# A change to a kernel

A Trainium2 kernel in raw Bass. Each change is traced through the code before it is run; then its result is given, and at the end why.

## The inputs

From the reference program:

~~~python
D_MODEL = 2048
BATCH = 1
SEQ = 256
DEPTH = 1
SGU_WIDTH = D_MODEL // 2
SGU_CHUNK = 128
SGU_GROUPS = 8
SGU_GROUP_DIM = SGU_WIDTH // SGU_GROUPS
HY_WIDTH = D_MODEL // 2
HY_ORDER = 2
HY_SHORT = 3
HY_EMB = 33
HY_BANDS = (HY_EMB - 1) // 2
HY_FILTER_HIDDEN = 64
HY_DIRS = 2
HY_DECAY_TARGET = 1e-2
HY_FAST_DECAY = 0.3
HY_SLOW_DECAY = 1.5
HY_FILTER_INIT_SCALE = 0.05
N_BRANCHES = 2
D_FF = 4 * D_MODEL
IN_WIDTH = 2 * SGU_WIDTH + (HY_ORDER + 1) * HY_WIDTH + N_BRANCHES * D_MODEL
N_MOD = 6
DEEPNORM_ALPHA = (2.0 * DEPTH) ** 0.25
DEEPNORM_BETA = (8.0 * DEPTH) ** -0.25
LN_EPS = 1e-5
DEPTH_2 = 2
PLE_DIM = 256
POOL_EXPAND = 2
E_POOL = POOL_EXPAND * D_MODEL
POOL_WINDOWS = (2, 4, 8, 16)
N_POOL_GROUPS = len(POOL_WINDOWS)
G_POOL = E_POOL // N_POOL_GROUPS
N_HEADS = D_MODEL // 128
Q_RANK = 512
KV_RANK = 512
NOPE_DIM = 128
ROPE_DIM = 64
V_DIM = 128
QK_DIM = NOPE_DIM + ROPE_DIM
E_MLA = N_HEADS * V_DIM
ROPE_THETA = 10000.0
Q_BLOCK = 128
NEG_INF = -1e30
def setup_inputs(seed=0):
    out = dict(first_inputs(seed))
    for name, value in second_inputs(seed + 1).items():
        if name != "x":
            out[name + "_2"] = value
    return out
def setup_inputs(seed=0):
    import zlib
    import numpy as np
    out = dict(_drawn_inputs(seed))
    spreads = {}
    factors = {'b_ada': 4.589,
     'b_in': 8.0,
     'sgu_ln_g': 8.0,
     'sgu_ln_b': 8.0,
     'sgu_b': 8.0,
     'hy_conv_b': 8.0,
     'hy_w1': 5.372,
     'hy_b1': 8.0,
     'hy_w2': 4.528,
     'hy_b2': 8.0,
     'hy_freq': 8.0,
     'hy_w3': 4.513,
     'b_o': 4.278,
     'b_m1': 8.0,
     'b_m2': 3.976,
     'post_norm_2': 2.74,
     'pool_scale_2': 3.306,
     'mla_q_norm_2': 5.577,
     'mla_kv_norm_2': 3.804,
     'ple_norm_2': 23.172}
    for name, (base, spread) in spreads.items():
        noise = np.random.default_rng([zlib.crc32(name.encode()), seed]).standard_normal(out[name].shape)
        drawn = base * np.exp(spread * noise) if base else spread * noise
        out[name] = __import__('jax').numpy.asarray(drawn.astype(out[name].dtype))
    for name, factor in factors.items():
        out[name] = (out[name] * factor).astype(out[name].dtype)
    return out
~~~

## The kernel

This version passes the check below. Parts that the changes do not touch are left out, as marked.

~~~python
from contextlib import ExitStack
import math
import numpy as np
import concourse.bass as bass
from concourse import mybir
from concourse.alu_op_type import AluOpType as ALU
F32 = mybir.dt.float32
F32R = mybir.dt.float32r
I32 = mybir.dt.int32
ACT = mybir.ActivationFunctionType
AX = mybir.AxisListType
ds = bass.ds
P = 128
S = 256
D = 2048
KT = D // P
W1 = D // 2
FF = 4 * D
CH = 512
# ... lines 20 to 26 left out
NOPE, ROPE, VD = 128, 64, 128
# ... lines 28 to 30 left out
HID = 64
# ... lines 32 to 39 left out
def tables():
# ... lines 41 to 44 left out
    tokens = np.concatenate([np.arange(0, S, 2), np.arange(1, S, 2)])
# ... lines 46 to 84 left out
        self.columns = False
# ... lines 86 to 123 left out
def rounds(eng, stage, body, last=False):
    n = stage.rounds
    end = n - 1 if last else n
# ... lines 127 to 132 left out
def block_kernel(nc, a, out):
    ctx = ExitStack()
    ST = stages()
# ... lines 136 to 138 left out
    def at(name, kb, shape, dt=F32):
        return nc.alloc_sbuf_tensor_at(name, [P, *shape], dt, offset=16512 + int(kb * KB))
# ... lines 141 to 143 left out
    res = at("res", 64, [2, D])
# ... lines 145 to 154 left out
    w3 = at("w3", 148, [4 * W1])
    w3_sum = at("w3_sum", 120, [2 * W1])
    feats = at("feats", 164, [S])
    w1 = at("w1", 165, [HID])
    w2 = at("w2", 165.25, [HID])
    hid_arg = at("hid_arg", 166, [S])
# ... lines 161 to 243 left out
    ident = at("ident", 202, [P])
# ... lines 245 to 269 left out
    lat_ss = at("lat_ss", 206.875, [3, 4])
    sm_max = at("sm_max", 206.75, [4, 2])
# ... lines 272 to 277 stand in the diff
    fm_ps = [ps[:, 4 + 2 * g:6 + 2 * g, :].rearrange("p a (b s) -> p (a b) s", s=S) for g in range(2)]
    xT_ps = [ps[:, 2 * g:2 + 2 * g, :].rearrange("p a (b s) -> p (a b) s", s=S) for g in range(2)]
# ... lines 280 to 285 left out
    half_used = sem("half_used")
# ... lines 287 to 297 left out
    hidden_in = sem("hidden_in")
    w3_in = sem("w3_in")
    matrices_in = sem("matrices_in")
    tables_in = sem("tables_in")
    sgu_turned = sem("sgu_turned")
    x_loaded = sem("x_loaded")
# ... lines 304 to 313 left out
    filt_mm = sem("filt_mm")
    filt_win = sem("filt_win")
    w3_ready = sem("w3_ready")
# ... lines 317 to 326 left out
    spec_stored = [sem(f"spec_stored{i}") for i in range(4)]
# ... lines 328 to 415 left out
    ADA_COLS = [0, 1, 3, 2, 4, 5]
# ... lines 417 to 420 left out
    def chunk_end(st, i, c):
        pattern = "".join(f + r for f, r in st.chunks[:c + 1])
        return st.half(i, pattern.rindex("w")) + 2
    def end(st):
        return chunk_end(st, st.rounds - 1, len(st.chunks) - 1)
# ... lines 426 to 429 left out
    def wait_spectra(eng):
        for slot in range(4):
            eng.wait_ge(spec_stored[slot], 16)
# ... lines 433 to 438 left out
    def first_half(q, c, half):
        return ST["first"].half(0, group_weights(q, c)) + half + 1
    def spec_bank(it, m):
        return 4 + 2 * m if it < 2 else 6
# ... lines 443 to 454 left out
    def cols(c):
        return slice(c * CH, (c + 1) * CH)
    def wait_chunk(eng, st, c, t):
        if c < 3:
            eng.wait_ge(half_used, chunk_end(st, c if st.rounds > 1 else 0, c if st.rounds == 1 else 0))
        elif t == 0:
            eng.wait_ge(first_done, 1 + [ST[name] for name in WIDE].index(st))
        else:
            eng.wait_ge(half_used, end(st))
    @block.sync
    def _(sync):
# ... lines 466 to 486 left out
        def by_chunk(w, q, col, kts=4, width=CH):
            return w.rearrange("(k p) n -> p k n", p=P)[:, kts * q:kts * (q + 1), ds(col, width)]
        w_ada = a["w_ada"][0].rearrange("(k p) n -> p k n", p=P)
        def ada(n, block_n):
            col = ADA_COLS[block_n] * D
# ... lines 492 to 617 left out
        for n in range(6):
            heads, part = (slice(8 * n, 8 * n + 8), slice(NOPE, QK)) if n < 2 else \
                (slice(4 * n - 8, 4 * n - 4), slice(0, NOPE))
            load(ST["w_uq"], 0, n, tuple(w_uq[:, k, heads, part] for k in range(4)))
        for n in range(8):
            heads, part = slice(n // 2 * 4, n // 2 * 4 + 4), slice(n % 2 * NOPE, n % 2 * NOPE + VD)
# ... lines 624 to 630 left out
        for c in range(3):
            sync.wait_ge(res_ready, RES_GATE[1] + c + 1)
            sync.dma_start(rows_out[:, :, cols(c)], res[:, :, cols(c)]).then_inc(out_stored, 16)
        for t in range(2):
            sync.wait_ge(res_ready, RES_GATE[1] + 4 + t)
            sync.dma_start(rows_out[:, t, cols(3)], res[:, t, cols(3)]).then_inc(out_stored, 16)
        sync.wait_ge(out_stored, 80)
    @block.gpsimd
    def _(pool):
        steps = [0]
        def then(ins):
            steps[0] += 1
            ins.then_inc(g_step, 1)
            pool.wait_ge(g_step, steps[0])
# ... lines 645 to 649 left out
        def start_acc(b):
# ... lines 651 to 653 left out
            col = ADA_COLS[b] * D
            pool.dma_start(buf[0:1, :], a["b_ada"][:, col:col + D]).then_inc(acc_ready[ADA_ACC[b]], 16)
        matrices = [
            (window[:], a["k_window"].rearrange("(t p) n -> p t n", p=P)),
            (dft[:, 0:2], a["k_dft"][0:2].rearrange("m (t p) n -> p m t n", p=P)),
# ... lines 659 to 673 stand in the diff
            b, o = n // 2, n % 2
            pool.dma_start(spec[:].rearrange("p a n -> p (a n)"), spec_dram[o, b]).then_inc(spec_in, 16)
# ... lines 676 to 703 left out
        pool.wait_ge(half_used, end(ST["mix"]))
        pool.wait_ge(mix_ready, 4)
        pool.dma_start(res[:], a["x"][0].rearrange("(t p) n -> p t n", p=P)).then_inc(x_again, 16)
        pool.wait_ge(normed_ready, 2)
        start_acc(5)
        def load_ln(c):
            for n, name in enumerate(("ln1_g", "ln1_b", "b_m2")):
                pool.dma_start(lnp[c % 2][:, n], a[name][0, cols(c)].partition_broadcast(P)).then_inc(ln_in[c % 2], 16)
# ... lines 712 to 718 left out
        pool.wait_ge(half_used, end(ST["m2"]))
# ... lines 720 to 726 left out
        pool.wait_ge(half_used, end(ST["pool_g"]))
        pool.dma_start(post_g[0][:], a["post_norm_2"][0].partition_broadcast(P)).then_inc(post_in[0], 16)
        pool.wait_ge(half_used, end(ST["gate0"]))
# ... lines 730 to 736 left out
    def _(pe):
        mm = nc.tensor.matmul
        def products(st, i, j, half, kt, hi, lo, banks, first, last, tiles=(0, 1)):
            slot = st.half_slot(j, half)
            pe.wait_ge(lo_split, st.half(i, j) + half + 1)
            for c in range(2):
# ... lines 743 to 745 left out
                for t in tiles:
                    bank = banks(c, t)
# ... lines 748 to 752 left out
            if 1 in tiles:
                ins.then_inc(half_used, 1)
# ... lines 755 to 826 left out
        def chunk_fm(st, i, c, m):
# ... lines 828 to 830 left out
            for kind in "".join(st.chunks[c]):
                if kind == "w":
                    for half in range(2):
                        slot = st.half_slot(j, half)
                        pe.wait_ge(lo_split, st.half(i, j) + half + 1)
                        for e in range(2):
                            k = kt + e
                            for ct in range(4):
                                wh, wl = (w[slot][:, e * CH + ct * P:e * CH + (ct + 1) * P] for w in (w_hi, w_lo))
                                to = ps[:, 2 * (m % 2) + ct // 2, ct % 2 * S:(ct % 2 + 1) * S]
                                mm(to, wl, x_hi[:, k, :], start=k == 0 and ct % 2 == 0, stop=False,
                                   skip_group_check=True)
                                mm(to, wh, x_hi[:, k, :], start=False, stop=False, skip_group_check=True)
                                ins = mm(to, wh, x_lo[:, k, :], start=False, stop=k == KT - 1,
                                         skip_group_check=True)
                        ins.then_inc(half_used, 1)
                        kt += 2
                j += 1
        def turn(g, src, q, slot=None):
# ... lines 850 to 852 left out
            for k in range(4):
                for t in range(2):
                    ins = nc.tensor.transpose(fm_ps[slot][:, k, t * P:(t + 1) * P],
                                              src[:, t, (4 * q + k) * P:(4 * q + k + 1) * P], ident[:])
            ins.then_inc(fm_full, 1)
        def turn_heads(g, q):
            pe.wait_ge(fm_empty, g - 1)
            for k in range(4):
                for t in range(2):
                    ins = nc.tensor.transpose(fm_ps[g % 2][:, k, t * P:(t + 1) * P],
                                              o_tm[:, 4 * q + k, t, :], ident[:])
            ins.then_inc(fm_full, 1)
        def ada_sum(b, bank):
            pe.wait_ge(ada_added, 16 * (b + 1))
            for k in range(KT):
                ins = mm(ps[:, bank, k:k + 1], acc[ADA_ACC[b]][:, k * P:(k + 1) * P], ones[:, 0:1],
                         start=True, stop=True)
            ins.then_inc(ada_summed, 1)
        pe.wait_ge(ident_in, 16)
# ... lines 872 to 877 stand in the diff
        def turn_vectors():
            pe.wait_ge(vectors_in, 16 * N_VECTORS)
            nc.tensor.transpose(ps[:, 3, 0:P], rows_a[:], ident[:])
            nc.tensor.transpose(ps[:, 3, P:2 * P], rows_b[:], ident[:])
            nc.tensor.transpose(ps[:, 3, 3 * P:3 * P + 120], rows_c[0:120, :], ident[0:120, 0:120])
            nc.tensor.transpose(ps[:, 3, 264:328], rows_d[0:64, :], ident[0:64, 0:64])
            pe.wait_ge(pos_ready, 1)
# ... lines 885 to 891 stand in the diff
            for k in range(4):
                for t in range(2):
                    ins = nc.tensor.transpose(xT_ps[q % 2][:, k, t * P:(t + 1) * P],
                                              res[:, t, (4 * q + k) * P:(4 * q + k + 1) * P], ident[:])
            ins.then_inc(fm_full, 1)
        def filter_product(it, d):
            o, c = it // 2, it % 2
            if it == 1:
                pe.wait_ge(spec_copied, 1 + d)
            elif it > 1:
# ... lines 902 to 909 stand in the diff
            for f in range(2):
                for t in range(2):
                    ins = mm(ps[:, spec_bank(it, m) + f, :], dft[:, m, t, f * P:(f + 1) * P],
                             (h_sum, h_dif)[m][:, t, :], start=t == 0, stop=t == 1)
            ins.then_inc(spec_mm, 1)
        def group_sum(q):
# ... lines 916 to 922 left out
            for n in range(8):
                ins = mm(ps[:, sum_bank(q), n:n + 1], group_acc[q % 2][:, n * P:(n + 1) * P], ones[:, 0:1],
# ... lines 925 to 927 left out
        def group_half(q, c, half, first=None, last=None):
            pe.wait_ge(fm_lo if half else h_lo, q + 1)
            products(st, 0, group_weights(q, c), half, 4 * q + 2 * half, x_hi, x_lo, pair(c),
                     q == 0 and half == 0 if first is None else first, q == 3 and half == 1 if last is None else last)
        def group_unit(q, c, first=None, last=None):
            group_half(q, c, 0, first, False if last is not None else None)
# ... lines 934 to 947 stand in the diff
        turn_x(1)
        spectrum(1, 0)
        turn_x(2)
# ... lines 951 to 959 stand in the diff
        group_half(0, 1, 1)
        group_half(0, 2, 0)
        spectrum(2, 1)
        group_half(0, 2, 1)
# ... lines 964 to 966 left out
        group_unit(1, 0)
        spectrum(3, 0)
        group_half(1, 1, 0)
        filter_product(3, 1)
        group_half(1, 1, 1)
        group_half(1, 2, 0)
        spectrum(3, 1)
        group_half(1, 2, 1)
        group_sum(2)
        for c in range(3):
            group_unit(2, c)
        group_unit(0, 3, True, True)
        group_sum(3)
        pe.wait_ge(mod_group, 4)
        group_unit(1, 3, True, False)
        for c in range(3):
            group_unit(3, c)
        st = ST["in_vu"]
        for n, j in enumerate(j for j, kind in enumerate(st.pattern) if kind == "w"):
            for half in range(2):
                products(st, 0, j, half, 4 * (2 + n) + 2 * half, x_hi, x_lo, pair(3), False, n + half == 2)
        st = ST["in_h"]
# ... lines 989 to 995 stand in the diff
                                                  ident[:])
                    ins.then_inc(sgu_turned, 1)
        pe.wait_ge(sgu_wT_out, 1)
        pe.wait_ge(vn_ready, 2)
        for t in range(2):
            for g in range(8):
                ins = mm(ps[:, 4 + 2 * t + g // 4, (g % 4) * P:(g % 4 + 1) * P], sgu_wT[:, g],
# ... lines 1003 to 1010 left out
        def turn_signal(n):
# ... lines 1012 to 1019 left out
            for t in range(2):
                for ct in range(4):
                    ins = nc.tensor.transpose(ps[:, 6 + t, ct * P:(ct + 1) * P], hy[b][:, 0, ct, t:S:2], ident[:])
            ins.then_inc(tm_full, 1)
        def forward(n):
# ... lines 1025 to 1030 left out
            for m in range(2):
                for t in range(2):
                    bank = ps[:, 4 + 2 * m + t, :]
                    mm(bank, dft_hi[:, m, t, 0:P], hy_lo[:, t, :], start=True, stop=False)
                    mm(bank, dft_hi[:, m, t, 0:P], hy_hi[:, t, :], start=False, stop=False)
                    ins = mm(bank, dft_lo[:, m, t, 0:P], hy_hi[:, t, :], start=False, stop=True)
            ins.then_inc(hy_f, 1)
        def inverse(n):
            pe.wait_ge(hy_split, 2 * n + 2)
            for ct in range(4):
                part = slice(ct * P, (ct + 1) * P)
                bank = ps[:, 4 + ct // 2, ct % 2 * S:(ct % 2 + 1) * S]
# ... lines 1043 to 1164 left out
        for layer in range(2):
# ... lines 1166 to 1198 left out
        for half in range(2):
            pe.wait_ge(lo_split, st.half(0, 0) + half + 1)
            slot = st.half_slot(0, half)
            for q in range(8):
                wh, wl = (w[slot][:, q * ROPE:(q + 1) * ROPE] for w in (w_hi, w_lo))
                k = 8 * half + q
                bank = ps[0:ROPE, 0, 0:S]
# ... lines 1206 to 1208 left out
            ins.then_inc(half_used, 1)
        def head_columns(st, n, m, hi, lo):
            for half in range(2):
# ... lines 1212 to 1221 left out
                ins.then_inc(half_used, 1)
# ... lines 1223 to 1250 left out
        def head_score(h):
# ... lines 1252 to 1256 left out
            for t in range(2):
                keys = slice(0, (t + 1) * P)
                bank = ps[:, 5, t * P:(2 * t + 1) * P]
# ... lines 1260 to 1269 left out
        def head_value(h):
# ... lines 1271 to 1280 left out
            mm(ps[:, 7, P:2 * P], pt[:, 2], v[:, 1], start=False, stop=True).then_inc(o_mm, 1)
# ... lines 1282 to 1332 left out
    def _(act):
        steps = [0]
        def then(ins):
            steps[0] += 1
            ins.then_inc(s_step, 1)
            act.wait_ge(s_step, steps[0])
# ... lines 1339 to 1341 left out
        def round_half(st, i, j, half):
# ... lines 1343 to 1345 left out
            if not isinstance(h, int) or h >= SLOTS:
                act.wait_ge(half_used, h - (SLOTS - 1))
            n = st.size // 2
            nc.scalar.copy(by_ktile(st, w_hi[st.half_slot(j, half)][:, 0:n]), raw_half(st, j, half)).then_inc(hi_split, 1)
        def run_at(st, i, hooks):
            n = 0
            for j, kind in enumerate(st.pattern):
                for half in range(2 if kind == "w" else 0):
                    if n in hooks:
                        hooks[n]()
                    round_half(st, i, j, half)
                    n += 1
            if n in hooks:
                hooks[n]()
        def run(st, i, hook, before=None, tail=None):
# ... lines 1361 to 1376 left out
        def direct(g, hi, scale=None, slot=None):
            act.wait_ge(fm_full, g + 1)
            bank = fm_ps[g % 2 if slot is None else slot]
            if scale is None:
                ins = nc.scalar.copy(hi, bank)
            else:
                for k in range(4):
                    ins = nc.scalar.activation(hi[:, k], bank[:, k], ACT.Copy, scale=scale[:, k:k + 1])
            ins.then_inc(direct_hi, 1)
        def direct_affine(g, q, scale, bias):
# ... lines 1387 to 1389 left out
            for k in range(2):
                n = 4 * q + k
                ins = nc.scalar.activation(y_fm[q % 2][:, k], fm_ps[g % 2][:, k], ACT.Identity, scale=scale[:, n:n + 1],
# ... lines 1393 to 1397 left out
        def affine(scale, bias, q):
            def read(k, o, i):
                n = 4 * q + k
                if bias is None:
                    return nc.scalar.activation(o, i, ACT.Copy, scale=scale[:, n:n + 1])
                return nc.scalar.activation(o, i, ACT.Identity, scale=scale[:, n:n + 1], bias=bias[:, n:n + 1])
            return read
        def rows(name):
# ... lines 1406 to 1414 stand in the diff
            (rows_a[96:128, :], rows("ple_norm_2")), (pos_i[0:2, :], rows("positions_2")),
            (rows_b[0:32, :], rows("pool_scale_2")), (rows_b[32:36, :], rows("mla_q_norm_2")),
# ... lines 1417 to 1419 left out
            (rows_c[0:24, :], rows("b_in")[2 * W1 // P:5 * W1 // P]),
# ... lines 1421 to 1424 left out
        ]
        assert len(vectors) == N_VECTORS
# ... lines 1427 to 1433 stand in the diff
        nc.scalar.activation(sig_c[:], ps[:, 4, 0:KT], ACT.Sigmoid).then_inc(c_sig, 1)
        act.wait_ge(rows_zeroed, 1)
        for dst, src in vectors[0:4]:
# ... lines 1437 to 1442 stand in the diff
        def x_turned(q):
            act.wait_ge(fm_full, q + 1)
            nc.scalar.copy(xT[:, 4 * q:4 * q + 4, :], xT_ps[q % 2]).then_inc(fm_empty, 1)
        def spectrum_out(it, m):
            act.wait_ge(spec_mm, 2 * it + m + 1)
            bank = spec_bank(it, m)
            nc.scalar.copy(spec_out[it][:, 2 * m:2 * m + 2], ps[:, bank:bank + 2, :]).then_inc(spec_copied, 1)
        def spectrum_store(it):
            act.wait_ge(spec_copied, 2 * it + 2)
            act.dma_start(spec_dram[it // 2, it % 2], spec_out[it][:].rearrange("p a n -> p (a n)")) \
                .then_inc(spec_stored[it], 16)
        def group_hi(q, half):
# ... lines 1455 to 1457 left out
            for k in (2 * half, 2 * half + 1):
                n = 4 * q + k
                ins = nc.scalar.activation(y_fm[q % 2][:, k], xT[:, n], ACT.Identity, scale=mod[:, 1, n:n + 1],
# ... lines 1461 to 1463 left out
            part = slice(2 * half, 2 * half + 2)
            nc.scalar.copy(x_hi[:, 4 * q + 2 * half:4 * q + 2 * half + 2], y_fm[q % 2][:, part]) \
                .then_inc(fm_hi if half else h_hi, 1)
        st = ST["first"]
# ... lines 1468 to 1475 stand in the diff
        x_turned(2)
# ... lines 1477 to 1484 stand in the diff
        spectrum_out(2, 1)
        group_hi(1, 0)
        group_hi(1, 1)
        group_round(1, 1)
        group_round(1, 2)
        spectrum_out(3, 0)
        group_round(2, 0)
# ... lines 1492 to 1494 left out
        for q, c in ((2, 1), (2, 2), (0, 3)):
            group_round(q, c)
        act.wait_ge(half_used, first_half(0, 3, 1))
        nc.scalar.copy(part_u[:], ps[:, 6:8, :]).then_inc(part_kept, 1)
        group_round(1, 3)
        group_hi(3, 0)
        group_hi(3, 1)
        for c in range(3):
            group_round(3, c)
        def gelu(n):
            act.wait_ge(pair_empty, n + 1)
            part = vu[:, n // 2, :, (n % 2) * CH:(n % 2 + 1) * CH]
            nc.scalar.activation(part, part, ACT.Gelu).then_inc(gelu_done, 1)
# ... lines 1508 to 1511 left out
        def round_dft(m):
            act.wait_ge(fm_lo, 4)
            if m:
# ... lines 1515 to 1522 stand in the diff
        def conv_center(n):
            act.wait_ge(half_used, chunk_end(ST["in_h"], n // 2, n % 2) if n < 4 else chunk_end(ST["in_h2"], 0, n - 4))
            act.wait_ge(pair_empty, 4 + n)
            if n >= 2:
                act.wait_ge(conv_done, n - 1)
            if n == 0:
                act.wait_ge(fm_full, 4)
                wait_spectra(act)
            z = z_fm[n % 2]
            for ct in range(4):
                ins = nc.scalar.activation(z[:, ct], ps[:, 2 * (n % 2) + ct // 2, ct % 2 * S:(ct % 2 + 1) * S],
                                           ACT.Identity, bias=conv_column("z", n, ct))
            ins.then_inc(pair_empty, 1)
            act.wait_ge(pair_empty, 5 + n)
            for ct in range(4):
                ins = nc.scalar.activation(hy[n // 3][:, n % 3, ct], z[:, ct], ACT.Identity,
                                           scale=conv_column("w", n, ct, 1), bias=conv_column("b", n, ct))
            ins.then_inc(z_fm_ready, 1)
        def sgu_std(i, c):
# ... lines 1542 to 1551 stand in the diff
                nc.scalar.activation(rstd[:, 0], rstd[:, 0], ACT.Sqrt).then_inc(std_ready, 1)
        st = ST["in_h"]
# ... lines 1554 to 1686 left out
        def pool_sigmoid(i, c):
            n = i * 2 + c
            act.wait_ge(half_used, chunk_end(ST["pool_g"], i, 2 * c + 1))
# ... lines 1690 to 1693 left out
            for t in range(2):
                ins = nc.scalar.activation(pool_gate[:, t], ps[:, 2 + t, :], ACT.Sigmoid,
                                           scale=rms[:, RMS_X2, 2, t:t + 1])
# ... lines 1697 to 1727 left out
        def proj_copy(layer, n):
# ... lines 1729 to 1731 left out
            act.wait_ge(half_used, st.half(0, n // 2) + n % 2 + 1)
            nc.scalar.copy(proj[layer][:, :, cols(n)], ps[:, 2 * (m % 2):2 * (m % 2) + 2, :]).then_inc(pair_empty, 1)
# ... lines 1734 to 1738 left out
        def gate_sigmoid(layer, c, tiles=(0, 1)):
# ... lines 1740 to 1744 left out
            else:
                act.wait_ge(half_used, chunk_end(st, c, 0))
            if c >= 2:
                act.wait_ge(res_ready, RES_GATE[layer] + c - 1)
            for t in tiles:
                ins = nc.scalar.activation(gate_sig_tm[c % 2][:, t], pair_bank(m, t), ACT.Sigmoid,
                                           scale=rms[:, RMS_H[layer], 2, t:t + 1])
# ... lines 1752 to 1782 left out
        def rope_sines():
            act.wait_ge(angles, 1)
            for table in (rope_cos, rope_sin):
                nc.scalar.activation(table[:], table[:], ACT.Sin).then_inc(sines, 1)
# ... lines 1787 to 1815 left out
        def tokens_out(st, n, m, to, c):
            act.wait_ge(half_used, chunk_end(st, 0, n))
            nc.scalar.copy(to[:, :, cols(c)], ps[:, 2 * (m % 2):2 * (m % 2) + 2, :]).then_inc(pair_empty, 1)
        def heads_out(st, n, m, to, c):
            act.wait_ge(half_used, chunk_end(st, 0, n))
# ... lines 1821 to 1869 left out
        def mla_sigmoid(c):
            st, m = ST["mla_g"], 103 + c
            act.wait_ge(half_used, chunk_end(st, 0, c))
            if c:
                act.wait_ge(o_gated, c)
            for t in range(2):
                ins = nc.scalar.activation(mla_sig[c][:, t], pair_bank(m, t), ACT.Sigmoid,
                                           scale=rms[:, RMS_H2, 2, t:t + 1])
# ... lines 1878 to 1898 left out
    def _(dve):
        steps = [0]
        tt, tsc, stt = nc.vector.tensor_tensor, nc.vector.tensor_scalar, nc.vector.scalar_tensor_tensor
        def then(ins):
            steps[0] += 1
            ins.then_inc(v_step, 1)
            dve.wait_ge(v_step, steps[0])
# ... lines 1906 to 1914 left out
        def run_at(st, i, hooks, ada=None):
            n = n_a = 0
            for j, kind in enumerate(st.pattern):
                if kind == "a":
                    block_n, kk = ada(i, n_a)
                    add_ada(st, i, j, block_n, kk)
                    n_a += 1
                for half in range(2 if kind == "w" else 0):
                    if n in hooks:
                        hooks[n]()
                    rest_half(st, i, j, half)
                    n += 1
            if n in hooks:
                hooks[n]()
        def add_ada(st, i, j, block_n, kk):
# ... lines 1930 to 1936 left out
            stt(out=buf[:], in0=raw[st.slot(j)][:], scalar=cond[:, ds(kk, 1)], in1=buf[:], op0=ALU.mult,
                op1=ALU.add).then_inc(ada_added, 1)
# ... lines 1939 to 1957 left out
        def direct_rest(g, d, hi, lo, scale=None):
            dve.wait_ge(direct_hi, d + 1)
            bank = fm_ps[g % 2]
            if scale is None:
                ins = tt(lo, bank, hi.bitcast(F32), ALU.subtract)
            else:
                for k in range(4):
                    ins = stt(out=lo[:, k], in0=bank[:, k], scalar=scale[:, k:k + 1], in1=hi[:, k].bitcast(F32),
# ... lines 1966 to 1973 left out
        def vectors_turned():
            dve.wait_ge(setup_tr, 1)
            nc.vector.tensor_copy(pos[:], ps[:, 3, 2 * P:2 * P + 2])
            nc.vector.tensor_copy(fm_a[:], ps[:, 3, 0:P])
            nc.vector.tensor_copy(fm_c[:], ps[:, 3, 3 * P:3 * P + 120])
            nc.vector.tensor_copy(fm_d[:], ps[:, 3, 264:296])
            nc.vector.tensor_copy(fm_e[:, 0], ps[:, 3, 296:296 + KT])
            tsc(fm_e[:, 1], ps[:, 3, 296 + KT:328], 1.0, None, ALU.add)
            nc.vector.tensor_copy(fm_b[:], ps[:, 3, P:2 * P]).then_inc(vectors_out, 1)
            dve.wait_ge(vectors_out, 1)
        def sine_arg(buf, n, k):
            then(tsc(n, buf, INV_2PI, MAGIC, ALU.mult, ALU.add))
            then(tsc(n, n, MAGIC, None, ALU.subtract))
            for c in TWO_PI:
                then(stt(out=buf, in0=n, scalar=-c, in1=buf, op0=ALU.mult, op1=ALU.add))
# ... lines 1989 to 1994 stand in the diff
            sine_arg(hid_arg[0:HID, :], hid_n[0:HID, :], layer).then_inc(hid_red, 1)
        def filter_part(it, d):
            dve.wait_ge(filt_mm, 2 * it + d + 1)
            if it:
                dve.wait_ge(spec_mm, 2 * it + d - 1)
# ... lines 2000 to 2008 stand in the diff
            for t in range(2):
                then(tsc(rope_sin[:, t], freq[:], pos[:, t:t + 1], None, ALU.mult))
            then(sine_arg(rope_sin[:], ang_n[:], 0))
            then(tsc(rope_cos[:], rope_sin[:], math.pi / 2, None, ALU.add))
            sine_arg(rope_cos[:], ang_n[:], 0).then_inc(angles, 1)
        def add_first(q, u):
            st, j = ST["first"], group_ada(q, u)
            dve.wait_ge(raw_full[st.slot(j)], st.landed(0, j))
            if u:
                dve.wait_ge(ada_added, 8 * q + u)
            elif q >= 2:
                dve.wait_ge(group_summed, q - 1)
            buf = group_acc[q % 2]
            for e in range(2):
                part = raw[st.slot(j)][:, e * 2 * CH:(e + 1) * 2 * CH]
                gain = cond[:, 2 * u + e:2 * u + e + 1]
                if u + e == 0:
                    ins = tsc(buf[:], part, gain, None, ALU.mult)
                else:
                    ins = stt(out=buf[:], in0=part, scalar=gain, in1=buf[:], op0=ALU.mult, op1=ALU.add)
                if e == 0:
                    then(ins)
            ins.then_inc(ada_added, 1)
        def group_scale(q):
            dve.wait_ge(group_summed, q + 1)
            part = slice(4 * q, 4 * q + 4)
            tt(mod[:, 0:2, part], ps[:, sum_bank(q), 0:8].rearrange("p (b k) -> p b k", b=2), fm_e[:, :, part], ALU.add) \
                .then_inc(mod_group, 1)
        def group_lo(q, half):
            dve.wait_ge(fm_hi if half else h_hi, q + 1)
            part = slice(4 * q + 2 * half, 4 * q + 2 * half + 2)
# ... lines 2040 to 2043 left out
        def group_start(q):
            add_first(q, 0)
            group_scale(q - 1)
# ... lines 2047 to 2070 stand in the diff
        filter_part(2, 0)
        add_first(1, 3)
        group_rest(0, 2)
        add_first(1, 4)
        add_first(1, 5)
        filter_part(2, 1)
        group_rest(1, 0)
        add_first(1, 6)
        add_first(1, 7)
        group_start(2)
        filter_part(3, 0)
        group_rest(1, 1)
        add_first(2, 2)
        add_first(2, 3)
        group_rest(1, 2)
        add_first(2, 4)
        add_first(2, 5)
        filter_part(3, 1)
        group_rest(2, 0)
        add_first(2, 6)
        add_first(2, 7)
        group_start(3)
        group_rest(2, 1)
        add_first(3, 2)
        add_first(3, 3)
        group_rest(2, 2)
        add_first(3, 4)
        group_rest(0, 3)
        add_first(3, 5)
        add_first(3, 6)
        add_first(3, 7)
# ... lines 2102 to 2107 left out
        def out_of_pair(done, m, out_):
            dve.wait_ge(half_used, done)
# ... lines 2110 to 2113 left out
            bank = 2 * m if m < 4 else 2 * (m % 2)
# ... lines 2115 to 2118 left out
            tt(out_, ps[:, bank:bank + 2, :], bias, ALU.add).then_inc(pair_empty, 1)
        def vu_out(m):
            done = first_half(3, m, 1) if m < 3 else end(ST["in_vu"])
            if m == 2:
                dve.wait_ge(spec_stored[1], 16)
            out_of_pair(done, m, vu[:, m // 2, :, (m % 2) * CH:(m % 2 + 1) * CH])
        def conv_sides(n):
            dve.wait_ge(z_fm_ready, n + 1)
            z, to = z_fm[n % 2], hy[n // 3]
            col = n % 3 * (W1 // P) + n // 3 * 4
            for tap in (0, 2):
                for ct in range(4):
                    o, i = to[:, n % 3, ct], z[:, ct]
                    o, i = (o[:, 1:S], i[:, 0:S - 1]) if tap == 0 else (o[:, 0:S - 1], i[:, 1:S])
                    w = CONV["w"] + 24 * tap + col + ct
                    ins = stt(out=o, in0=i, scalar=fm_c[:, w:w + 1], in1=o, op0=ALU.mult, op1=ALU.add)
                if tap == 0:
                    then(ins)
            ins.then_inc(conv_done, 1)
        def gate_out_(n):
            if n >= 2:
                dve.wait_ge(gate_stored[n % 2], 16 * (n // 2))
            out_of_pair(chunk_end(ST["in_g"], n // 2, n % 2), 10 + n, gate_out[n % 2][:])
        def split_dft(m):
            dve.wait_ge(spec_mm, 8)
            dve.wait_ge(dft_round, m // 2 + 1)
            part = slice(0, S if m else P)
            tt(dft_lo[:, m:m + 2, :, part], dft[:, m:m + 2, :, part], dft_hi[:, m:m + 2, :, part].bitcast(F32),
               ALU.subtract).then_inc(dft_split, 1)
        run_at(ST["in_vu"], 0, {0: lambda: vu_out(0), 2: lambda: vu_out(1), 4: lambda: (split_dft(0), vu_out(2))},
# ... lines 2149 to 2154 left out
        def sgu_norm():
            dve.wait_ge(gelu_done, 2)
            for t in range(2):
                moments(vu[:, 0], W1, t)
            tsc(rstd[:, 0], mv[:, :, 1], LN_EPS, None, ALU.add).then_inc(var_ready, 1)
        def sgu_scaled(t):
            if t == 0:
                dve.wait_ge(std_ready, 1)
                then(nc.vector.reciprocal(rstd[:, 1], rstd[:, 0]))
                dve.wait_ge(sgu_consts, 32)
            v = vu[:, 0, t]
# ... lines 2166 to 2173 stand in the diff
            for t in range(2):
                dve.wait_ge(sgu_mm, t + 1)
                for g in range(8):
                    u = vu[:, 1, t, g * P:(g + 1) * P]
                    ins = stt(out=u, in0=ps[:, 4 + 2 * t + g // 4, (g % 4) * P:(g % 4 + 1) * P],
                              scalar=fm_b[:, COL["sgu_b"] + g:COL["sgu_b"] + g + 1], in1=u, op0=ALU.add, op1=ALU.mult)
            ins.then_inc(sgu_out, 1)
        def in_h2(i, c):
            conv_sides(3 + c)
# ... lines 2183 to 2185 left out
        def even_and_odd(n):
# ... lines 2187 to 2189 left out
            tt(hy_re[:, 0], ps[:, 4, :], odd[:, 0], ALU.add)
            then(tt(hy_re[:, 1], ps[:, 4, :], odd[:, 0], ALU.subtract))
            tt(ps[:, 4, :], ps[:, 6, :], odd[:, 1], ALU.add)
# ... lines 2193 to 2200 left out
        def multiply_im(n):
# ... lines 2202 to 2206 left out
            tt(k_im, k_im, hy_tmp[:], ALU.add).then_inc(hy_prod, 1)
# ... lines 2208 to 2219 left out
        def regate(n):
# ... lines 2221 to 2226 left out
            for ct in range(4):
                y, col = hy[b][:, 0, ct], COL["skip"] + 8 * o + 4 * b + ct
# ... lines 2229 to 2260 left out
        def mix_out(i, branch):
            n = i % 2
            dve.wait_ge(half_used, chunk_end(ST["mix"], 0, 2 * i + branch))
# ... lines 2264 to 2269 left out
            else:
                tt(mix_b[:], banks, gate_in[n][:, 1], ALU.mult).then_inc(pair_empty, 1)
                dve.wait_ge(pair_empty, 18 + 2 * i + 2)
                tt(mixed[n][:], mixed[n][:], mix_b[:], ALU.add).then_inc(mix_ready, 1)
# ... lines 2274 to 2348 left out
        def copy_pair(st, i, c, slot, to, free=None):
            dve.wait_ge(half_used, chunk_end(st, i, c))
# ... lines 2351 to 2369 left out
        def first_norm():
# ... lines 2371 to 2376 left out
            tsc(mod[:, 3], ps[:, 0, 0:KT], 1.0, None, ALU.add).then_inc(mod_ready, 1)
# ... lines 2378 to 2380 left out
            tt(mod[:, 5], mod[:, 5], mod[:, 2], ALU.add).then_inc(mod_ready, 1)
# ... lines 2382 to 2412 left out
        def ff_prepare(c):
# ... lines 2414 to 2421 left out
            tt(part, part, wide(shift), ALU.add).then_inc(prep_done, 1)
# ... lines 2423 to 2465 left out
        def pool_u_out(n):
            dve.wait_ge(half_used, chunk_end(ST["pool_u"], n // 2, n % 2))
# ... lines 2468 to 2488 left out
        def x2_out(n):
# ... lines 2490 to 2494 left out
            tt(part, part, wide(ln2_b[:, cols(n)]), ALU.add).then_inc(res_ready, 1)
# ... lines 2496 to 2591 left out
        def gate_add(layer, c, tiles=(0, 1)):
# ... lines 2593 to 2596 left out
            tt(res[:, part, cols(c)], res[:, part, cols(c)], gated, ALU.add).then_inc(res_ready, 1)
# ... lines 2598 to 2640 left out
        def latent_in(which):
            dve.wait_ge(half_used, chunk_end(ST["mla_in"], 0, which))
# ... lines 2643 to 2684 left out
        def w_uq_hook(i, c):
            if c == 0:
                dve.wait_ge(half_used, end(ST["k_pe"]))
# ... lines 2688 to 2790 left out
~~~

## The check

Each version is built for the chip and then run in the instruction-level simulator with its race detector on. The run must end, and the outputs must be finite and agree with the reference within bounds. A version can fail by a data race, a semaphore race, a deadlock, NaN or inf, wrong values, a read of memory that it has not written, or a refusal by the build. The simulator fills memory that was never written with NaN and refuses most reads of bytes that still belong to an earlier tile.

## Change 1, to the kernel above

~~~diff
--- before.py
+++ after.py
@@ -272,6 +272,8 @@
     sm_sum = at("sm_sum", 206.78125, [4, 2])
     sm_inv = at("sm_inv", 206.8125, [4, 2])
     hid_cols = at("hid_cols", 206.9375, [3])
+    hid_rows = at("hid_rows", 168, [HID])
+    hid_neg = at("hid_neg", 169, [S])
     COL = dict(pool_scale=0, q_norm=32, kv_norm=36, sgu_b=40, c=48, ln1_g=64, ln1_b=80, skip=100)
     CONV = dict(z=0, w=24, b=96)
     ps = ctx.enter_context(nc.psum_tensor("ps", [P, 8, CH], F32))
@@ -659,15 +661,18 @@
         ]
         for dst, src in matrices:
             pool.dma_start(dst, src).then_inc(matrices_in, 16)
-        pool.wait_ge(w3_in, 16)
-        pool.dma_start(res[:], a["x"][0].rearrange("(t p) n -> p t n", p=P)).then_inc(x_loaded, 16)
+        pool.wait_ge(w3_in, 64)
+        x_rows = a["x"][0].rearrange("(t p) n -> p t n", p=P)
+        for c in range(4):
+            pool.dma_start(res[:, :, cols(c)], x_rows[:, :, cols(c)]).then_inc(x_loaded, 16)
         pool.wait_ge(filt_mm, 8)
         start_acc(2)
         pool.wait_ge(group_summed, 4)
         start_acc(3)
-        pool.wait_ge(half_used, first_half(3, 1, 1))
+        pool.wait_ge(half_used, end(ST["in_vu"]))
         pool.dma_start(sgu_raw[:], a["sgu_w"][0].rearrange("g q p -> q g p")).then_inc(tables_in, 16)
         pool.dma_start(dft[:, 2:4], a["k_dft"][2:4].rearrange("m (t p) n -> p m t n", p=P)).then_inc(tables_in, 16)
+        pool.wait_ge(half_used, chunk_end(ST["in_h"], 0, 0))
         pool.dma_start(sgu_g[:], a["sgu_ln_g"][0].partition_broadcast(P)).then_inc(sgu_consts, 16)
         pool.dma_start(sgu_b[:], a["sgu_ln_b"][0].partition_broadcast(P)).then_inc(sgu_consts, 16)
         def load_spec(n):
@@ -872,6 +877,7 @@
         pe.wait_ge(c_in, 16)
         nc.tensor.transpose(ps[:, 4, 0:KT], c_rows[0:KT, :], ident[0:KT, 0:KT]).then_inc(c_turned, 1)
         pe.wait_ge(hidden_in, 96)
+        nc.tensor.transpose(ps[0:HID, 1, 0:3], hid_rows[0:3, :], ident[0:3, 0:3])
         mm(ps[0:HID, 0, 0:S], w1[0:EMB, :], feats[0:EMB, :], start=True, stop=True).then_inc(hid_mm, 1)
         pe.wait_ge(hid_sin, 1)
         mm(ps[0:HID, 0, 0:S], w2[0:HID, :], hid_arg[0:HID, :], start=True, stop=True).then_inc(hid_mm, 1)
@@ -885,7 +891,7 @@
             nc.tensor.transpose(ps[:, 3, 2 * P:2 * P + 2], pos_f[0:2, :], ident[0:2, 0:2]).then_inc(setup_tr, 1)
         def turn_x(q):
             if q == 0:
-                pe.wait_ge(x_loaded, 16)
+                pe.wait_ge(x_loaded, 64)
                 pe.wait_ge(vectors_out, 1)
             if q >= 2:
                 pe.wait_ge(fm_empty, q - 1)
@@ -902,8 +908,14 @@
                 pe.wait_ge(spec_copied, 2 * it + d)
             for t in range(2):
                 col = o * W1 + c * CH
-                part = w3[0:HID, 2 * W1 + col:2 * W1 + col + CH] if d else w3_sum[0:HID, col:col + CH]
-                ins = mm(ps[:, spec_bank(it, d) + t, :], hid_arg[0:HID, t * P:(t + 1) * P], part, start=True, stop=True)
+                bank, tokens = ps[:, spec_bank(it, d) + t, :], slice(t * P, (t + 1) * P)
+                bwd = w3[0:HID, 2 * W1 + col:2 * W1 + col + CH]
+                if it == 0:
+                    mm(bank, hid_arg[0:HID, tokens], w3[0:HID, 0:CH], start=True, stop=False)
+                    ins = mm(bank, (hid_neg if d else hid_arg)[0:HID, tokens], bwd, start=False, stop=True)
+                else:
+                    part = bwd if d else w3_sum[0:HID, col:col + CH]
+                    ins = mm(bank, hid_arg[0:HID, tokens], part, start=True, stop=True)
             ins.then_inc(filt_mm, 1)
         def spectrum(it, m):
             pe.wait_ge(filt_win, 2 * it + m + 1)
@@ -934,14 +946,15 @@
             group_half(q, c, 1, False if first is not None else None, last)
         pe.wait_ge(hid_sin, 2)
         pe.wait_ge(cond_ready, 1)
-        pe.wait_ge(w3_ready, 2)
+        pe.wait_ge(w3_in, 64)
         pe.wait_ge(ones_set, 2)
-        pe.wait_ge(matrices_in, 32)
         filter_product(0, 0)
         filter_product(0, 1)
+        pe.wait_ge(matrices_in, 32)
         spectrum(0, 0)
         turn_vectors()
         spectrum(0, 1)
+        pe.wait_ge(w3_ready, 2)
         filter_product(1, 0)
         filter_product(1, 1)
         turn_x(0)
@@ -951,9 +964,8 @@
         turn_x(3)
         group_sum(0)
         spectrum(1, 1)
-        group_half(0, 0, 0)
+        group_unit(0, 0)
         filter_product(2, 0)
-        group_half(0, 0, 1)
         spectrum(2, 0)
         group_half(0, 1, 0)
         filter_product(2, 1)
@@ -989,7 +1001,7 @@
         for i in range(2):
             for c in range(2):
                 chunk_fm(st, i, c, 4 + 2 * i + c)
-                if i + c == 0:
+                if 2 * i + c == 1:
                     pe.wait_ge(tables_in, 32)
                     for g in range(8):
                         ins = nc.tensor.transpose(ps[:, 4 + g // 4, (g % 4) * P:(g % 4 + 1) * P], sgu_raw[:, g],
@@ -1406,9 +1418,8 @@
             return a[name].rearrange("a (k p) -> (a k) p", p=P)
         soon = [
             (feats[0:EMB, :], a["k_feats"], hidden_in), (w1[0:EMB, :], a["hy_w1"][0], hidden_in),
-            (w2[0:HID, :], a["hy_w2"][0], hidden_in), (hid_cols[0:HID, 0:1], a["hy_b1"].rearrange("a k -> k a"), hidden_in),
-            (hid_cols[0:HID, 1:2], a["hy_b2"].rearrange("a k -> k a"), hidden_in),
-            (hid_cols[0:HID, 2:3], a["hy_freq"].rearrange("a k -> k a"), hidden_in),
+            (w2[0:HID, :], a["hy_w2"][0], hidden_in), (hid_rows[0:1, :], a["hy_b1"], hidden_in),
+            (hid_rows[1:2, :], a["hy_b2"], hidden_in), (hid_rows[2:3, :], a["hy_freq"], hidden_in),
         ]
         vectors = [
             (rows_a[0:64, :], rows("b_m1")), (rows_a[64:96, :], rows("pre_norm_2")),
@@ -1427,7 +1438,9 @@
         act.dma_start(ident[:], a["k_ident"]).then_inc(ident_in, 16)
         for dst, src, done in soon:
             act.dma_start(dst, src).then_inc(done, 16)
-        act.dma_start(w3[0:HID, :], a["hy_w3"][0]).then_inc(w3_in, 16)
+        for part in range(4):
+            columns = slice(part * W1, (part + 1) * W1)
+            act.dma_start(w3[0:HID, columns], a["hy_w3"][0][:, columns]).then_inc(w3_in, 16)
         act.wait_ge(ones_set, 1)
         nc.scalar.activation(warm[:], ones[:], ACT.Sigmoid)
         act.wait_ge(c_turned, 1)
@@ -1437,6 +1450,8 @@
             act.dma_start(dst, src).then_inc(vectors_in, 16)
         for layer in range(2):
             act.wait_ge(hid_red, layer + 1)
+            if layer:
+                nc.scalar.activation(hid_neg[0:HID, :], hid_arg[0:HID, :], ACT.Sin, scale=-1.0)
             nc.scalar.activation(hid_arg[0:HID, :], hid_arg[0:HID, :], ACT.Sin).then_inc(hid_sin, 1)
         for dst, src in vectors[4:]:
             act.dma_start(dst, src).then_inc(vectors_in, 16)
@@ -1468,8 +1483,8 @@
         def group_round(q, c):
             round_unit(st, 0, group_weights(q, c))
         spectrum_out(0, 0)
+        group_round(0, 0)
         spectrum_out(0, 1)
-        group_round(0, 0)
         x_turned(0)
         x_turned(1)
         spectrum_out(1, 0)
@@ -1477,8 +1492,10 @@
         x_turned(3)
         group_hi(0, 0)
         group_hi(0, 1)
+        group_round(0, 1)
         spectrum_out(1, 1)
-        group_round(0, 1)
+        spectrum_store(0)
+        spectrum_store(1)
         group_round(0, 2)
         spectrum_out(2, 0)
         group_round(1, 0)
@@ -1515,8 +1532,7 @@
                 act.wait_ge(tables_in, 32)
             part = slice(0, S if m else P)
             nc.scalar.copy(dft_hi[:, m:m + 2, :, part], dft[:, m:m + 2, :, part]).then_inc(dft_round, 1)
-        run_at(ST["in_vu"], 0, {0: lambda: spectrum_store(1), 2: lambda: (gelu(0), spectrum_store(0)),
-                                4: lambda: (gelu(1), spectrum_store(2), round_dft(0), gelu(2), spectrum_store(3))})
+        run_at(ST["in_vu"], 0, {2: lambda: gelu(0), 4: lambda: (gelu(1), round_dft(0), gelu(2))})
         def conv_column(name, n, ct, tap=0):
             col = CONV[name] + 24 * tap + n % 3 * (W1 // P) + n // 3 * 4 + ct
             return fm_c[:, col:col + 1]
@@ -1527,6 +1543,8 @@
                 act.wait_ge(conv_done, n - 1)
             if n == 0:
                 act.wait_ge(fm_full, 4)
+                act.wait_ge(spec_stored[0], 16)
+            if n == 1:
                 wait_spectra(act)
             z = z_fm[n % 2]
             for ct in range(4):
@@ -1542,10 +1560,12 @@
             n = 2 * i + c
             if n == 0:
                 gelu(3)
-                round_dft(2)
+                spectrum_store(2)
+                spectrum_store(3)
             else:
-                if n == 1:
+                if n == 2:
                     sgu_wT_copy()
+                    round_dft(2)
                 conv_center(n - 1)
             if n == 1:
                 act.wait_ge(var_ready, 1)
@@ -1989,6 +2009,8 @@
             return tsc(buf, buf, SIN_MAX, -SIN_MAX, ALU.min, ALU.max)
         def hidden(layer):
             dve.wait_ge(hid_mm, layer + 1)
+            if layer == 0:
+                then(nc.vector.tensor_copy(hid_cols[0:HID, :], ps[0:HID, 1, 0:3]))
             bias = hid_cols[0:HID, layer:layer + 1]
             freq = hid_cols[0:HID, 2:3]
             then(tsc(hid_arg[0:HID, :], ps[0:HID, 0, 0:S], bias, freq, ALU.add, ALU.mult))
@@ -2000,9 +2022,9 @@
             c, bank = it % 2, spec_bank(it, d)
             tt((h_sum, h_dif)[d][:], ps[:, bank:bank + 2, :], window[:, :, c * CH:(c + 1) * CH], ALU.mult).then_inc(filt_win, 1)
         def filter_weights():
-            dve.wait_ge(w3_in, 16)
-            fwd, bwd = w3[0:HID, 0:2 * W1], w3[0:HID, 2 * W1:4 * W1]
-            tt(w3_sum[0:HID, :], fwd, bwd, ALU.add).then_inc(w3_ready, 1)
+            dve.wait_ge(w3_in, 64)
+            fwd, bwd = w3[0:HID, CH:2 * W1], w3[0:HID, 2 * W1 + CH:4 * W1]
+            tt(w3_sum[0:HID, CH:], fwd, bwd, ALU.add).then_inc(w3_ready, 1)
             dve.wait_ge(w3_ready, 1)
             tt(bwd, fwd, bwd, ALU.subtract).then_inc(w3_ready, 1)
         def rope_angles():
@@ -2047,24 +2069,24 @@
             add_first(q, 1)
             group_lo(q - 1, 0)
             group_lo(q - 1, 1)
+        add_first(0, 0)
         hidden(0)
-        add_first(0, 0)
+        add_first(0, 1)
         hidden(1)
-        add_first(0, 1)
-        filter_weights()
         add_first(0, 2)
         add_first(0, 3)
         filter_part(0, 0)
-        filter_part(0, 1)
+        filter_weights()
         positions()
         add_first(0, 4)
-        vectors_turned()
+        filter_part(0, 1)
         add_first(0, 5)
         group_rest(0, 0)
+        vectors_turned()
+        add_first(0, 6)
         filter_part(1, 0)
+        add_first(0, 7)
         filter_part(1, 1)
-        add_first(0, 6)
-        add_first(0, 7)
         group_start(1)
         group_rest(0, 1)
         add_first(1, 2)
@@ -2166,8 +2188,8 @@
             then(tsc(v, v, mv[:, t, 0:1], rstd[:, 1, t:t + 1], ALU.subtract, ALU.mult))
             then(tt(v, v, sgu_g[:], ALU.mult))
             tt(v, v, sgu_b[:], ALU.add).then_inc(vn_ready, 1)
-        run_at(ST["in_h"], 0, {4: lambda: vu_out(3), 6: lambda: split_dft(2), 8: sgu_norm, 12: lambda: conv_sides(0)}, lambda i, n: (2, 4 + n))
-        run_at(ST["in_h"], 1, {0: lambda: sgu_scaled(0), 4: lambda: conv_sides(1), 8: lambda: sgu_scaled(1),
+        run_at(ST["in_h"], 0, {4: lambda: vu_out(3), 8: sgu_norm, 12: lambda: conv_sides(0)}, lambda i, n: (2, 4 + n))
+        run_at(ST["in_h"], 1, {0: lambda: sgu_scaled(0), 4: lambda: conv_sides(1), 6: lambda: split_dft(2), 8: lambda: sgu_scaled(1),
                                12: lambda: conv_sides(2)}, lambda i, n: (2, 8 + n))
         def sgu_gate():
             dve.wait_ge(gelu_done, 4)
~~~

### Trace

1. The hunks in order.
- Buffers: `hid_rows` at 168 KB (64 fp32, 256 B) and `hid_neg` at 169 KB (256 fp32, 1 KB).
- gpsimd: `w3_in` wait becomes 64; x is loaded in four DMAs on `x_loaded`; the `sgu_raw`/`dft[:, 2:4]` loads wait for the end of `in_vu`; the sgu constants wait for a chunk of `in_h`.
- PE: transpose of `hid_rows[0:3]` into bank 1; `x_loaded` 64; `filter_product` for `it == 0` becomes two accumulating matmuls; `matrices_in` and `w3_ready` waits move later; `group_unit(0, 0)` is merged; the sgu transposes move to `2 * i + c == 1`.
- ACT: bias rows go to `hid_rows`; w3 comes in four DMAs; an extra Sin goes to `hid_neg`; `group_round`, `spectrum_store` and `round_dft` move; the spectra waits are split.
- DVE: a copy bank 1 -> `hid_cols`; `filter_weights` on columns from CH; the early program is reordered; `split_dft(2)` moves to the second `in_h` round.

2. New buffers. `feats` is 164..165, `w1` 165..165.25, `w2` 165.25..165.5, `hid_arg` 166..167, and `w3` ends at 164. `hid_rows` takes 168..168.25 and `hid_neg` 169..170, clear of these printed ones. Other occupants of 168..170 lie in left-out lines and cannot be decided.

3. Who writes `hid_rows`? Three ACT DMAs write `hid_rows[0:1]`, `[1:2]` and `[2:3]`, each on `hidden_in`. With feats, w1 and w2 that makes six DMAs, 6 x 16 = 96, and PE has `pe.wait_ge(hidden_in, 96)` before the transpose. Input [3, 64], identity [3, 3], output `ps[0:64, 1, 0:3]`: legal shapes, all fp32. The `hid_mm` increment sits on the following matmul, and the Trainium skill's TensorE page states that matmuls complete in program order. DVE waits `hid_mm` 1, copies, and `then(...)` waits before `hid_cols` is used as a scalar. That path closes.

4. `hid_neg`: the ACT writes sin(-arg) after `hid_red` 2, then overwrites `hid_arg` in place, with `hid_sin` on the second activation. The ACT queue is strict FIFO, and PE waits `hid_sin` 2 before `filter_product(0, 0)`. Partitions 0..63 are written and partitions 0..63 are read.

5. Arithmetic of `filter_product`. For `it = 0`, o = c = 0 and col = 0. d = 0 gives h*fwd + h*bwd; d = 1 gives h*fwd + (-h)*bwd. These are the former sum and difference. Each bank gets start then stop, alone in its bank. For it = 1, col = 512: `w3_sum[512:1024]` is in the written range CH.., and `bwd` is 2*W1+512.., also in the rewritten range. For it = 3, col = 1536 to 2047 ends exactly at 2*W1. Does `filter_weights` overwrite the it = 0 columns while PE reads them? It writes from 2*W1+CH, and PE reads 2*W1..2*W1+CH; disjoint. The `w3_in` total is 4 x 16 = 64 and every printed wait asks for 64, so the sum needs no order among the four.

6. x: four DMAs, 64 in total, and `turn_x(0)` waits 64. Any other reader of `x_loaded` would be in left-out lines.

7. Moved wait. Before the change PE had `pe.wait_ge(matrices_in, 32)` ahead of `filter_product(0, 0)`. Now `filter_product(0, 0)` and `filter_product(0, 1)` issue first, and the wait stands ahead of `spectrum(0, 0)`. For PE itself this suffices: the products read `hid_arg`, `hid_neg` and `w3`, and `dft` is first read in `spectrum`. Who else relied on it? The gpsimd list `matrices` loads `window[:]` and `dft[:, 0:2]`, two DMAs, 32 in all. The window is read on DVE in `filter_part`: `tt((h_sum, h_dif)[d][:], ps[:, bank:bank + 2, :], window[:, :, c * CH:(c + 1) * CH], ALU.mult)`.

8. What orders that read? `filter_part(0, 0)` waits `filt_mm` >= 1; the `spec_mm` wait applies only `if it:`. The whole body is printed between the listing and the hunk, and it holds no `matrices_in` wait. In the old code `filt_mm` 1 came after PE's `matrices_in` 32, which carried the window's completion across to DVE. In the new code `filt_mm` 1 follows `hid_sin` 2, `cond_ready`, `w3_in` 64 and `ones_set` 2. `w3_in` and `hidden_in` are incremented by ACT's DMAs. None of the printed increments comes from the window DMA.

9. Does DVE's own program supply the order earlier? Its printed sequence is `add_first(0, 0)`, `hidden(0)`, `add_first(0, 1)`, `hidden(1)`, `add_first(0, 2)`, `add_first(0, 3)`, `filter_part(0, 0)`. `add_first` waits `raw_full`, `ada_added` and `group_summed`; `hidden` waits `hid_mm`. None is tied to `matrices_in`. The left-out DVE lines before this cannot be read; the printed ones give no such wait. Does the gpsimd DMA queue order it? The gpsimd engine goes on to wait `w3_in` and load x after issuing the matrices, and DVE waits on nothing of that before this point. Per the Trainium skill's DMA page, the data has landed only when the full semaphore count has arrived, so issue order gives nothing.

10. Middle trip: `filter_part(0, 1)` waits `filt_mm` 2, incremented by `filter_product(0, 1)`, also ahead of PE's `matrices_in` wait. By `filter_part(1, 0)`, `spec_mm` >= 1 comes from `spectrum(0, 0)`, after the wait, so later trips are ordered. The exposed reads are the first one or two, on columns 0..511 of the window.

11. Deadlock in the early order: PE's `spectrum(0, 0)` needs `filt_win` 1 from `filter_part(0, 0)`; `turn_vectors` needs `pos_ready`, and `positions()` follows only `filter_weights`, which needs `w3_in`. `spectrum(0, 1)` needs `filter_part(0, 1)`, after `add_first(0, 4)`. ACT's `group_round(0, 0)` stands between two `spectrum_out` calls, with `spec_mm` 1 met first. No cycle appears. The spectra stores precede `conv_center`; `wait_spectra` at n = 1 follows stores 2 and 3 issued in the n = 0 hook.

12. Weighing: the arithmetic and the printed hidden-layer path hold. The forecast is a data race on `window`: the gpsimd DMA writes it and DVE's `filter_part(0, 0)` reads it with no semaphore chain between them. It is an ordering fault on every schedule, even where the DMA happens to land in time.

Verdict before the run: it fails with a data race (chance of passing: 8 in 100).

### Result

The version failed with a data race.

~~~text
RaceCondition: Single-core race (core 0)
READ(window_73) without proper synchronization with prior op WRITE(window_73) that updates matrices_in to 16, but this READ only waited on matrices_in >= 0. The prior op is SDMA packets on SWDGE queue 0 (qPoolDynamic) engines 0,1,2,3,4,5,6,7,8,9,10,11,12,13,14,15 (#0 on engine 0).
Prior Instruction I-2038 :  PL DMACopy out=[dt.float32@window_73_set:[[2048, 128], [1024, 2], [1, 1024]]] in=[dt.float32@in_k_window_set:[[1024, 128], [131072, 2], [1, 1024]]] queue=qPoolDynamic mode=Copy oob_is_err=True cce_op=AluOpType.bypass single_packet=False ant_dge_precooked=False  update:S[matrices_in]+=16
Current Instruction I-18667 : DVE TensorTensor wait:S[filt_mm]>=1 out=[dt.float32@h_sum_83_set:[[1024, 128], [1, 1024]]] in=[dt.float32@ps_set+2048:[[4096, 128], [1, 1024]], dt.float32@window_73_set:[[2048, 128], [1024, 2], [1, 512]]] op=AluOpType.mult  update:S[filt_win]++1
~~~

## Trying a fix

Step 8 found this fault: the DVE read of `window_73` waits on `filt_mm` >= 1 and on `matrices_in` >= 0, beside the Pool write that raises `matrices_in` by 16. `filter_part(0, 0)` needs its own wait for 32, which also orders `filter_part(0, 1)`.

~~~diff
--- before.py
+++ after.py
@@ -2018,4 +2018,6 @@
         def filter_part(it, d):
             dve.wait_ge(filt_mm, 2 * it + d + 1)
+            if it + d == 0:
+                dve.wait_ge(matrices_in, 32)
             if it:
                 dve.wait_ge(spec_mm, 2 * it + d - 1)
~~~

The count of 32 is the whole of both DMAs in `matrices`, so the window has landed before any DVE read, and program order carries this to later trips. No new cycle appears, since gpsimd issues these loads before its `w3_in` wait. The main risk is a second fault hidden so far, such as a left-out occupant of `hid_rows` or `hid_neg`, or a reader of `spec_out` space freed later. A pass is more likely than not. Chance of passing: 80 in 100.

The patched version failed with a data race.

~~~text
RaceCondition: Single-core race (core 0)
WRITE(hy0_94) without proper synchronization with prior op READ(spec_out3_87) that updates spec_stored3 to 16, but this WRITE only waited on spec_stored3 >= 0. The prior op is SDMA packets on HWDGE queue of Activation (qActDynamicHW) engines 0,1,2,3,4,5,6,7,8,9,10,11,12,13,14,15 (#32 on engine 0).
Prior Instruction I-15505 : ACT DMACopy wait:S[spec_copied]>=8 out=[dt.float32@spec_dram_set+786432:[[2048, 128], [1, 2048]]] in=[dt.float32@spec_out3_87_set:[[2048, 128], [1, 2048]]] queue=qActDynamicHW mode=Copy oob_is_err=True cce_op=AluOpType.bypass single_packet=False ant_dge_precooked=True  update:S[spec_stored3]+=16
[cut]
~~~

### A second try, on top of the first

The run shows the `window` race gone; another that it hid now shows. A write of `hy0_94` waited only on `spec_stored3` >= 0, while store I-15505 still reads `spec_out3_87`; the two buffers overlap. The writer's line is cut. It is likely `conv_center(0)` on ACT, the first printed code that writes `hy[0]`. The change issues `spectrum_store(3)` in the `in_h` hook for n = 0 and runs `conv_center(0)` in the next, after a wait for `spec_stored[0]` alone; the hunk moved `wait_spectra` to n = 1, after that write. A repair must wait for `spec_stored[3]` before the first `hy[0]` write. Placing `wait_spectra` at n = 0 covers all four slots, the `z_fm` writes and, through `z_fm_ready`, the DVE writes of `conv_sides(0)`.

~~~diff
--- before.py
+++ after.py
@@ -1544,6 +1544,4 @@
             if n == 0:
                 act.wait_ge(fm_full, 4)
-                act.wait_ge(spec_stored[0], 16)
-            if n == 1:
                 wait_spectra(act)
             z = z_fm[n % 2]
~~~

All four stores are issued on ACT before `conv_center(0)`: 0 and 1 beside `spectrum_out(1, 1)`, 2 and 3 in the n = 0 hook. Each raises its own semaphore by 16, so the waits can be met and close no cycle. ACT program order carries them to every later `hy` and `z_fm` write of ACT. The remaining risk is a third fault behind this one, such as another user of the spectrum buffers in left-out lines or a moved sgu load. A pass is likely. Chance of passing: 82 in 100.

The patched version passed the check.

The passing run confirms both waits together: the direct wait of DVE for 32, and the four spectra waited for before `conv_center(0)`. The version was not run on a chip. Both faults are cured. Given up is the split that let the first `z_fm` write precede the end of stores 2 and 3. `wait_spectra` directly before the `hy` activations of n = 0 is another place, untested. That ACT makes the racing write stays likely, since the message's lines on the writer are cut; the two patched versions differ in this wait alone, so the wait is what removed the second race.

## Why change 1 failed

A wait on one engine also covers another only when the increment that the other waits for is ordered after it. In the passing kernel PE's wait on both matrix loads stood ahead of `filter_product(0, 0)`, so `filt_mm` carried their completion to DVE.

The second fault has the same rule for a buffer that is used again: a compute instruction may write its bytes only once the DMA that reads them has completed, and issue order on the same engine does not give that. Before the change `conv_center(0)` called `wait_spectra` ahead of its writes, and `conv_sides(0)` inherited that through `z_fm_ready`.

On a chip. The first fault could do harm too. The Trainium skill's DMA page states that data has landed only once the full count has arrived, so DVE could multiply by bytes not yet loaded. Whether the load would in fact be late is not run.

The trace in hindsight. The forecast of a data race on `window` was right. Steps 7 to 9 decided it: the moved PE wait, its former transitive cover for DVE, and the absence of any other printed link. Step 9 rested partly on left-out DVE lines, and the message's "only waited on matrices_in >= 0" settles that doubt.

False, step 11: "`turn_vectors` needs `pos_ready`, and `positions()` follows only `filter_weights`"; in the DVE list `positions()` also follows `filter_part(0, 0)`, which itself needs `filt_mm` 1. No cycle results, since `filt_mm` 1 comes before `turn_vectors` on PE.

Step 2 left other occupants of 168 to 170 KB undecided; the patched version keeps both buffers and passes.

The trace named no second fault, and there was one. Step 11 checked that the stores are issued ahead of `wait_spectra` at n = 1, which rules out a deadlock at that wait, but did not ask what `conv_center(0)` writes before that wait.

To carry over. When a wait is moved later on one engine, list what every engine reads or writes between the old place and the new, and check whether its only link to that DMA, a load that fills bytes or a store that still reads them, ran through the wait or through the increments now issued ahead of it.
